# A change to a kernel

A Trainium2 kernel in raw Bass. Each change is traced through the code before it is run; then its result is given, and at the end why.

## The inputs

From the reference program:

~~~python
D_MODEL = 1024
BATCH = 1
SEQ = 1024
DEPTH = 2
GRID_W = 64
CTX_LEN = 256
Q_BLOCK = 128
ROPE_THETA = 10000.0
EPS = 1e-6
N_EVEN = (DEPTH + 1) // 2
N_ODD = DEPTH // 2
A_HEADS = 8
A_Q_LORA = 256
A_KV_LORA = 128
A_NOPE = 64
A_ROPE = 32
A_QK = A_NOPE + A_ROPE
A_V = 64
A_WIDTH = A_HEADS * A_V
B_HEADS = 4
B_D = 64
B_V = 2 * B_D
B_WIDTH = B_HEADS * B_V
E_SIZES = (A_Q_LORA, A_KV_LORA, A_ROPE, A_WIDTH,
           2 * B_HEADS * B_D, 2 * B_HEADS * B_D, B_WIDTH, B_WIDTH)
E_IN = sum(E_SIZES)
E_MIX = A_WIDTH + B_WIDTH
C_HEADS = 8
C_KV_HEADS = 2
C_HD = 128
C_WIDTH = C_HEADS * C_HD
O_SIZES = (C_WIDTH, C_KV_HEADS * C_HD, C_KV_HEADS * C_HD, C_WIDTH)
O_IN = sum(O_SIZES)
kernel_name = 'hybrid_mla_diff_gqa_prefix_trunk'
_drawn_inputs = setup_inputs
def setup_inputs(seed: int = 0) -> dict:
    key = jax.random.key(seed)
    ks = iter(jax.random.split(key, 40))
    def nrm(shape, scale):
        return jax.random.normal(next(ks), shape, jnp.float32) * scale
    def gain(shape):
        return 1.0 + nrm(shape, 0.05)
    D = D_MODEL
    NE, NO = N_EVEN, N_ODD
    inputs = {}
    inputs['x'] = nrm((BATCH, SEQ, D), 1.0)
    inputs['c'] = nrm((BATCH, D), 1.0)
    inputs['ctx'] = nrm((BATCH, CTX_LEN, D), 1.0)
    inputs['c_ctx'] = nrm((D,), 1.0)
    inputs['e_norm_g'] = gain((NE, D))
    inputs['e_w_mod'] = nrm((NE, D, 3 * D), 0.5 * D ** -0.5)
    inputs['e_b_mod'] = nrm((NE, 3 * D), 0.02)
    inputs['e_w_in'] = nrm((NE, D, E_IN), D ** -0.5)
    inputs['a_g_cq'] = gain((NE, A_Q_LORA))
    inputs['a_w_uq'] = nrm((NE, A_Q_LORA, A_HEADS * A_QK), A_Q_LORA ** -0.5)
    inputs['a_g_ckv'] = gain((NE, A_KV_LORA))
    inputs['a_w_ukv'] = nrm((NE, A_KV_LORA, A_HEADS * (A_NOPE + A_V)), A_KV_LORA ** -0.5)
    inputs['a_g_qn'] = gain((NE, A_QK))
    inputs['a_g_kn'] = gain((NE, A_QK))
    inputs['b_g_qn'] = gain((NE, B_D))
    inputs['b_g_kn'] = gain((NE, B_D))
    inputs['b_lam_q1'] = nrm((NE, B_D), 0.1)
    inputs['b_lam_k1'] = nrm((NE, B_D), 0.1)
    inputs['b_lam_q2'] = nrm((NE, B_D), 0.1)
    inputs['b_lam_k2'] = nrm((NE, B_D), 0.1)
    inputs['b_g_out'] = gain((NE, B_V))
    inputs['e_w_out'] = nrm((NE, E_MIX, D), E_MIX ** -0.5)
    inputs['o_norm_g'] = gain((NO, D))
    inputs['o_w_mod'] = nrm((NO, D, 3 * D), 0.5 * D ** -0.5)
    inputs['o_b_mod'] = nrm((NO, 3 * D), 0.02)
    inputs['o_w_in'] = nrm((NO, D, O_IN), D ** -0.5)
    inputs['c_g_qn'] = gain((NO, C_HD))
    inputs['c_g_kn'] = gain((NO, C_HD))
    inputs['o_w_out'] = nrm((NO, C_WIDTH, D), C_WIDTH ** -0.5)
    return inputs
def setup_inputs(seed=0):
    import zlib
    import numpy as np
    out = dict(_drawn_inputs(seed))
    spreads = {}
    factors = {'ctx': 4.675,
     'e_norm_g': 8.0,
     'e_b_mod': 4.424,
     'a_g_cq': 8.0,
     'a_w_uq': 5.027,
     'a_g_ckv': 8.0,
     'a_g_qn': 8.0,
     'a_g_kn': 8.0,
     'b_g_qn': 8.0,
     'b_g_kn': 8.0,
     'b_lam_q1': 8.0,
     'b_lam_q2': 8.0,
     'b_lam_k2': 8.0,
     'b_g_out': 8.0,
     'o_norm_g': 8.0,
     'o_b_mod': 8.0,
     'c_g_qn': 8.0,
     'c_g_kn': 8.0}
    for name, (base, spread) in spreads.items():
        noise = np.random.default_rng([zlib.crc32(name.encode()), seed]).standard_normal(out[name].shape)
        drawn = base * np.exp(spread * noise) if base else spread * noise
        out[name] = __import__('jax').numpy.asarray(drawn.astype(out[name].dtype))
    for name, factor in factors.items():
        out[name] = (out[name] * factor).astype(out[name].dtype)
    return out
~~~

## The kernel

This version passes the check below. Parts that the changes do not touch are left out, as marked.

~~~python
from contextlib import ExitStack
import numpy as np
import concourse.bass as bass
from concourse import mybir
F32 = mybir.dt.float32
F32R = mybir.dt.float32r
ALU = mybir.AluOpType
ACT = mybir.ActivationFunctionType
AX = mybir.AxisListType.X
P = 128
D = 1024
KD = D // P
# ... lines 13 to 47 left out
def setup(nc, A, K, sem, PS):
    with ExitStack() as ctx:
# ... lines 50 to 56 left out
        kinds = {"A": (A_ROPE, A_QK), "B": (B_D, B_D), "C": (C_HD, C_HD)}
# ... lines 58 to 67 left out
        def _(sp):
# ... lines 69 to 72 left out
            for n, (q, k) in {"A": ("a_g_qn", "a_g_kn"), "B": ("b_g_qn", "b_g_kn"),
                              "C": ("c_g_qn", "c_g_kn")}.items():
# ... lines 75 to 129 left out
def plan_project(layer):
    jobs = []
    def mod(l, js):
        for j in js:
            jobs.append(("mod", l, j))
            if j < 4:
                jobs.append(("modT", l, j))
# ... lines 137 to 142 left out
    first = "c0" if layer == 0 else "kv"
    for t in range(NT):
        jobs.append(("row", first, t))
        if t + 2 < NT:
            norm(t + 2)
        if t:
            jobs.append(("rowT", first, t - 1))
    jobs.append(("rowT", first, NT - 1))
    if layer == 0:
        mod(0, (4, 5))
        chunks = ("bq", "bk")
        tiles = range(NT)
    else:
        chunks = ("q0", "q1")
        tiles = range(NCT, NT)
    prev = None
    for c in chunks:
        for t in tiles:
            jobs.append(("row", c, t))
            if prev:
                jobs.append(("rowT",) + prev)
            prev = (c, t)
    jobs.append(("rowT",) + prev)
    if layer == 0:
        for t in range(NT):
            jobs.append(("v", "bv", t))
# ... lines 169 to 175 left out
    for t in range(NT):
        jobs += [("row", "uq", t, 0), ("row", "uq", t, 1)]
        if prev is not None:
# ... lines 179 to 192 left out
def project(nc, A, K, sem, PS, layer):
# ... lines 194 to 215 left out
    for j in jobs:
        if j[0] == "row" and (j[1], j[2]) not in items:
            items.append((j[1], j[2]))
# ... lines 219 to 230 left out
    pieces, piece_of = [], {}
    for c in chunk_order:
# ... lines 233 to 238 left out
        for k, s in enumerate(srcs):
            piece_of[c, k] = len(pieces)
            pieces.append(s)
# ... lines 242 to 247 left out
    if layer == 0:
        m = mod_raws(mods[:4])
        w = chunk_raws("c0")
        for i, x in enumerate(m):
            raws.append(x)
            if i % 4 == 1:
                raws.append(w[i // 4])
# ... lines 255 to 270 left out
    for i, j in enumerate(jobs):
        if j[0] in ("row", "v", "gate"):
            pos.setdefault(j[1], []).append(j)
    seq = ["c0", "bq", "bk", "bv", "ga"] if layer == 0 else ["kv", "q0", "q1", "ga"]
    nxt = {"c0": ["bq"], "bq": ["bk"], "bk": ["bv"], "bv": ["ga"], "ga": ["u", "gb"]} if layer == 0 else \
        {"kv": ["q0"], "q0": ["q1"], "q1": ["ga"], "ga": ["gb"]}
    for c in seq:
        want = [p for n in nxt[c] for p in range(piece_of[n, 0], piece_of[n, 0] + (6 if n == "u" else KD))]
        at = pos[c]
        for k, p in enumerate(want):
            if layer == 0 and c == "ga" and k >= 8:
                split_at.setdefault(at[-1], []).append(p)
            else:
                split_at.setdefault(at[min(k, len(at) - 1)], []).append(p)
    chunk_of = {p: c for (c, _), p in piece_of.items()}
    with ExitStack() as ctx:
# ... lines 287 to 293 left out
        X = sb("x_rows", [P, 2, 768])
# ... lines 295 to 319 left out
        S = {}
        def s(name):
            if name not in S:
                S[name] = sem(L + name)
            return S[name]
# ... lines 325 to 430 left out
        def row_norm(dve, ch, c, t, r):
# ... lines 432 to 459 left out
            if prev is not None:
# ... lines 461 to 474 left out
        def _(sp):
            for i, r in enumerate(raws):
                if i >= RAW:
# ... lines 478 to 480 left out
                    elif o[2] < KD - 1:
# ... lines 482 to 484 left out
                if r[0] == "w":
                    src, n = pieces[r[1]]
# ... lines 487 to 492 left out
        def _(pool):
            def split(p):
# ... lines 495 to 498 left out
                n = pieces[p][1]
# ... lines 500 to 549 left out
        def _(act):
# ... lines 551 to 567 left out
            for j in jobs:
# ... lines 569 to 572 left out
                elif j[0] == "hT":
# ... lines 574 to 582 left out
                elif j[0] == "row":
# ... lines 584 to 596 left out
                    elif c == "uk":
# ... lines 598 to 623 left out
                elif j[0] in ("v", "rowT") and j in e_no:
# ... lines 625 to 629 left out
                elif j[0] == "gate":
# ... lines 631 to 635 left out
                if layer == 0:
                    t = c_split_at.get(j)
                    if t is not None:
# ... lines 639 to 643 left out
                    if t is not None:
                        load_c(act, t)
        @block.vector
        def _(dve):
            ch = Chain(nc, dve, s("chain"))
            x_stats(dve, ch, 0)
            for j in jobs:
# ... lines 651 to 668 left out
                elif j[0] == "modT":
# ... lines 670 to 673 left out
                elif j[0] == "hT":
# ... lines 675 to 695 left out
                elif j[0] == "row":
# ... lines 697 to 712 left out
                elif j[0] == "rowT" and j[1] == "c0":
# ... lines 714 to 720 left out
                elif j[0] in ("v", "rowT"):
# ... lines 722 to 726 left out
                if layer == 0:
                    t = c_split_at.get(j)
                    if t is not None:
# ... lines 730 to 733 left out
        def _(pe):
            def landed(c, k):
                pe.wait_ge(s("w_split"), piece_of[c, k] + 1)
            for j in jobs:
# ... lines 738 to 750 left out
                elif kind == "modT":
# ... lines 752 to 756 left out
                elif kind == "hT":
                    _, t, half = j
                    pe.wait_ge(s("xn"), t + 1)
                    for k in range(4):
                        last = nc.tensor.transpose(bank[:, k * P:(k + 1) * P],
                                                   xt[:, t % 2, (4 * half + k) * P:(4 * half + k + 1) * P], K["idn"][:])
                    last.then_inc(s("job"), 1)
                elif kind == "rowT":
                    c, t = j[1], j[2]
                    r = item_no[c, t]
                    pe.wait_ge(s("y_ready"), r + 1)
                    part = j[3] if len(j) > 3 else 0
                    nb, w = (3, P) if c == "c0" else (4, A_QK) if c in ("uq", "uk") else (2, P) if c == "kv" else (4, P)
                    src = X if c == "c0" else Y
                    for k in range(nb):
                        o = (4 * part + k) * w
                        last = nc.tensor.transpose(bank[0:w, k * P:(k + 1) * P], src[:, r % 2, o:o + w], K["idn"][:])
                    last.then_inc(s("job"), 1)
                elif kind in ("row", "v") and j[1] not in ("uq", "uk"):
                    c, t = j[1], j[2]
                    pe.wait_ge(s("h_low"), 2 * t + 2)
                    n = cols[c][1]
                    tok = slice(t * P, (t + 1) * P)
                    for k in range(KD):
                        if j == pos[c][0]:
                            landed(c, k)
                        w = piece_of[c, k] % WR
                        last = three_passes(nc, bank[:, 0:n], (hh[:, k, tok], hl[:, k, tok]),
                                            (wh[:, w, 0:n], wl[:, w, 0:n]), k == 0, k == KD - 1)
                    last.then_inc(s("job"), 1)
                elif kind == "gate":
                    _, c, jj, a, n = j
                    for k in range(KD):
                        if j == pos[c][0]:
                            landed(c, k)
                        w = piece_of[c, k] % WR
                        cs = slice(jj * P, (jj + 1) * P)
                        last = three_passes(nc, bank[:, 0:n], (wh[:, w, cs], wl[:, w, cs]),
                                            (hh[:, k, a:a + n], hl[:, k, a:a + n]), k == 0, k == KD - 1)
                    last.then_inc(s("job"), 1)
                else:
                    c, t, part = j[1:]
                    if c == "uq" and part == 0:
                        pe.wait_ge(s("c_split"), t + 1)
                    if t == 0:
                        landed("u", 5)
                    ks = (0, 1) if c == "uq" else (2,)
                    n = 384 if c == "uq" else 512
                    for k in ks:
                        w = piece_of["u", 2 * k + part] % WR
                        last = three_passes(nc, bank[:, 0:n], (chh[:, k * P:(k + 1) * P], cll[:, k * P:(k + 1) * P]),
                                            (wh[:, w, 0:n], wl[:, w, 0:n]), k == ks[0], k == ks[-1])
                    last.then_inc(s("job"), 1)
class Unit:
    def __init__(self, it, s, R, kv=None):
        self.it, self.s, self.R, self.kv = it, s, R, kv
    def value(self, a, c=0, per=1):
        return self.it * (a * self.R // per) + (a * (self.s // per) + c)
    def next(self, kv=None):
        return Unit(self.it, self.s + 1, self.R, kv)
    def wait(self, eng, sem, a, c=0, per=1):
        v = self.value(a, c, per)
        if not isinstance(v, int) or v > 0:
            eng.wait_ge(sem, v)
class Plan:
    def __init__(self, kind, layer, ctx_queries):
        self.kind, self.ctx = kind, ctx_queries
        self.maps = 2 if kind == "B" else 1
        self.rows = A_QK if kind == "A" else P
        self.queries = CTX if ctx_queries else 512
        self.keys = CTX if ctx_queries else TOK
        self.QT, self.KT = self.queries // P, self.keys // P
        self.SEG = self.keys // 256
        heads = {"A": A_HEADS, "B": B_HEADS, "C": C_HEADS}[kind]
        self.per_head = 1 if ctx_queries else 2
        self.units = heads * self.per_head
        self.R = 2 if kind == "C" else 4
        self.QS = 4 if ctx_queries else 2
        self.KS = 4 if ctx_queries else 2
        self.ring = 4 if ctx_queries else 5
        if ctx_queries:
# ... lines 838 to 874 stand in the diff
        R, n = self.R, self.units // self.R
        if self.kind == "C":
            segs = [(0, 1, False), (1, 3, True), (3, 4, False), (4, 7, True), (7, 8, False)]
        elif n > 2:
            segs = [(0, 1, False), (1, n - 1, True), (n - 1, n, False)]
        else:
            segs = [(0, n, False)]
        def kv(it0, s):
            return (it0 * R + s) // (R * n // 2) if self.kind == "C" else (s // self.per_head) % self.KS
        for a, b, loop in segs:
            if loop:
                with eng.Fori(a, b) as it:
                    for s in range(R):
                        u = Unit(it, s, R, kv(a, s))
                        yield u, u.next(kv(a, s + 1) if self.kind != "C" else kv(a, s))
            else:
                for it in range(a, b):
                    for s in range(R):
                        u = Unit(it, s, R, kv(it, s))
                        yield u, None if it == n - 1 and s == R - 1 else u.next(kv(it, s + 1))
def attention(nc, A, K, sem, PS, kind, layer, ctx_queries):
    pl = Plan(kind, layer, ctx_queries)
    L = f"{kind}{int(ctx_queries)}_"
    QN, QT, KT, C, NC, maps, ring = pl.queries, pl.QT, pl.KT, pl.C, pl.NC, pl.maps, pl.ring
    rows = pl.rows
    packed = kind == "A"
    n_kv = {"A": A_HEADS, "B": B_HEADS, "C": C_KV}[kind]
    nch = len(pl.chunks)
    with ExitStack() as ctx:
        def sb(name, shape, dt=F32):
            return ctx.enter_context(nc.sbuf_tensor(L + name, shape, dt))
        S = {}
        def s(name):
            if name not in S:
                S[name] = sem(L + name)
            return S[name]
        qh = sb("q_hi", [rows, pl.QS, maps, QN], F32R)
        ql = sb("q_lo", [rows, pl.QS, maps, QN], F32R)
        kh = sb("k_hi", [rows, pl.KS, maps, pl.keys], F32R)
        kl = None if kind == "B" else sb("k_lo", [rows, pl.KS, maps, pl.keys], F32R)
        vh = sb("v_hi", [P, pl.KS, KT, P], F32R)
        vl = None if packed else sb("v_lo", [P, pl.KS, KT, P], F32R)
        prob = sb("prob", [P, 2, maps, QT, pl.keys])
        th = sb("probT_hi", [P, ring, QN], F32R)
        tl = sb("probT_lo", [P, ring, QN], F32R)
        nm = sb("neg_max", [P, 2, maps, QT, NC])
        rs = sb("row_sum", [P, 2, maps, QT, NC])
        fc = sb("factor", [P, 2, maps, QT, NC])
        gn = sb("neg_max_all", [P, maps * QT])
        den = sb("denominator", [P, maps * QT])
        low = sb("out_low", [A_V, QN]) if packed else None
        od = sb("out_rows", [P, 2, QN])
        sc = [PS[:, 2 * b:2 * b + 2, :].rearrange("p a n -> p (a n)") for b in range(2)]
        tbank = [PS[:, 4 + b, :] for b in range(2)]
        obank = [PS[:, 6 + b, :] for b in range(2)]
        vrows = A_V if packed else P
        tok0 = 0 if ctx_queries else CTX
        base_q = 0 if kind == "C" else tok0
        n_qdma = 4 * maps if kind == "B" else 2
        n_kdma = 4 if kind == "B" else 2
        n_vdma = 2
        out_row0 = A_WIDTH if kind == "B" else 0
        out_col0 = 0 if kind == "C" else tok0
        block = ctx.enter_context(nc.Block())
        def q_head(u):
            return u.value(1, 0, pl.per_head)
        def load_q(sp, u):
            sl = u.s % pl.QS
            h = q_head(u)
            c0 = base_q + (0 if ctx_queries else 512 * (u.s % 2))
            cs = slice(c0, c0 + QN)
            q_in = s(f"q_in{sl}")
            for half, dst in (("h", qh), ("l", ql)):
                if kind == "A":
                    sp.dma_start(dst[:, sl, 0, :].bitcast(F32), A["qkA" + half][bass.ds(h, 1), :, cs].rearrange("a p n -> (a p) n"))\
                        .then_inc(q_in, 16)
                elif kind == "C":
                    sp.dma_start(dst[:, sl, 0, :].bitcast(F32), A["qC" + half][bass.ds(h, 1), :, cs].rearrange("a p n -> (a p) n"))\
                        .then_inc(q_in, 16)
                else:
                    for m in range(2):
                        for up in range(2):
                            src = A["qkB" + half][0, bass.ds(h, 1), m * B_D:(m + 1) * B_D, cs]
                            sp.dma_start(dst[up * B_D:(up + 1) * B_D, sl, m, :].bitcast(F32), src.rearrange("a p n -> (a p) n"))\
                                .then_inc(q_in, 16)
        def load_kv(sp, h, sl):
            kv_in = s(f"kv_in{sl}")
            ks = slice(0, pl.keys)
            if kind == "A":
                for half, dst in (("h", kh), ("l", kl)):
                    sp.dma_start(dst[:, sl, 0, :].bitcast(F32), A["qkA" + half][bass.ds(h + A_HEADS, 1), :, ks].rearrange("a p n -> (a p) n"))\
                        .then_inc(kv_in, 16)
                for i, half in enumerate("hl"):
                    sp.dma_start(vh[:, sl, :, i * A_V:(i + 1) * A_V].bitcast(F32),
                                 A["vA" + half].rearrange("(k p) (h n) -> p k h n", p=P, h=A_HEADS)[:, 0:KT, bass.ds(h, 1), :]
                                 .rearrange("p k a n -> p k (a n)")).then_inc(kv_in, 16)
            else:
                if kind == "C":
                    for half, dst in (("h", kh), ("l", kl)):
                        sp.dma_start(dst[:, sl, 0, :].bitcast(F32), A["kC" + half][h, :, ks]).then_inc(kv_in, 16)
                else:
                    for m in range(2):
                        for up, half in enumerate("hl"):
                            src = A["qkB" + half][1, bass.ds(h, 1), m * B_D:(m + 1) * B_D, ks]
                            sp.dma_start(kh[up * B_D:(up + 1) * B_D, sl, m, :].bitcast(F32), src.rearrange("a p n -> (a p) n"))\
                                .then_inc(kv_in, 16)
                nh = C_KV if kind == "C" else B_HEADS
                for half, dst in (("h", vh), ("l", vl)):
                    sp.dma_start(dst[:, sl, :, :].bitcast(F32),
                                 A["v" + kind + half].rearrange("(k p) (h n) -> p k h n", p=P, h=nh)[:, 0:KT, bass.ds(h, 1), :]
                                 .rearrange("p k a n -> p k (a n)")).then_inc(kv_in, 16)
        kv_dmas = 16 * (n_kdma + n_vdma)
        def wait_q(eng, u):
            eng.wait_ge(s(f"q_in{u.s % pl.QS}"), u.value(16 * n_qdma, 16 * n_qdma, pl.QS))
        def wait_kv(eng, u):
            if kind == "C":
                eng.wait_ge(s(f"kv_in{u.kv}"), kv_dmas)
            else:
                eng.wait_ge(s(f"kv_in{u.kv}"), u.value(kv_dmas, kv_dmas, pl.per_head * pl.KS))
        @block.sync
        def _(sp):
            for n in range(min(pl.KS, n_kv)):
                if n == 0:
                    load_q(sp, Unit(0, 0, pl.R))
                load_kv(sp, n, n)
            for n in range(1, pl.QS):
                load_q(sp, Unit(0, n, pl.R))
            def store(u):
                u.wait(sp, s("o_out"), 1, 1)
                h = q_head(u)
                c0 = out_col0 + (0 if ctx_queries else 512 * (u.s % 2))
                dst = A[f"oT{layer}"].rearrange("(h n) t -> h n t", n=vrows)[bass.ds(h + out_row0 // vrows, 1), :, c0:c0 + QN]
                sp.dma_start(dst.rearrange("a n t -> (a n) t"), od[0:vrows, u.s % 2, :]).then_inc(s(f"o_st{u.s % 2}"), 16)
            def loads(u):
                v = Unit(u.it, u.s + pl.QS, pl.R)
                known = isinstance(u.it, int)
                if not known or u.it * pl.R + u.s + pl.QS < pl.units:
                    u.wait(sp, s("scored"), C, C)
                    load_q(sp, v)
                if kind != "C" and u.s % pl.per_head == 0:
                    h1 = u.value(1, pl.KS - 1, pl.per_head)
                    first = known and u.it == 0 and u.s == 0
                    if not first and (not known or h1 < n_kv):
                        u.wait(sp, s("multiplied"), KT, 0)
                        load_kv(sp, h1, (u.s // pl.per_head + pl.KS - 1) % pl.KS)
            for u, nxt in pl.walk(sp):
                loads(u)
                store(u)
            for b in range(2):
                sp.wait_ge(s(f"o_st{b}"), 16 * (pl.units // 2))
        def probs_of(u, m, q, k0, n):
            return prob[:, u.s % 2, m, q, k0:k0 + n]
        def chunk_views(buf, pieces):
            n = pieces[0][2]
            return [(q, k0, n, buf[:, i * n:(i + 1) * n]) for i, (q, k0, n) in enumerate(pieces)]
        def both(eng, step):
            first = Unit(0, 0, pl.R, 0)
# ... lines 1032 to 1038 stand in the diff
                    step(u, nxt, part)
# ... lines 1040 to 1046 stand in the diff
                    if i == 0:
                        wait_q(pe, nxt)
                        wait_kv(pe, nxt)
                    nxt.wait(pe, s("exped"), C, i - 1)
                    buf = sc[(nxt.s * C + i) % 2]
                    sl = nxt.s % pl.QS
                    for q, k0, n, view in chunk_views(buf, pieces):
                        qs = slice(q * P, (q + 1) * P)
                        for o in range(0, n, 512):
                            w = min(512, n - o)
                            ks = slice(k0 + o, k0 + o + w)
                            out = view[:, o:o + w]
                            if kind == "B":
                                nc.tensor.matmul(out, ql[:, sl, m, qs], kh[:, nxt.kv, m, ks], start=True, stop=False)
                                last = nc.tensor.matmul(out, qh[:, sl, m, qs], kh[:, nxt.kv, m, ks], start=False, stop=True)
                            else:
                                last = three_passes(nc, out, (qh[:, sl, 0, qs], ql[:, sl, 0, qs]),
                                                    (kh[:, nxt.kv, 0, ks], kl[:, nxt.kv, 0, ks]), True, True)
                    last.then_inc(s("scored"), 1)
                elif what == "T":
                    seg = i // 2
                    if seg < pl.dve_segs:
                        u.wait(pe, s("norm_dve"), pl.dve_segs, seg + 1)
                    else:
                        u.wait(pe, s("norm_pool"), pl.SEG - pl.dve_segs, seg - pl.dve_segs + 1)
                    u.wait(pe, s("split"), KT, i - 1)
                    bank = tbank[i % 2]
                    for q in range(QT):
                        last = nc.tensor.transpose(bank[:, q * P:(q + 1) * P], probs_of(u, 0, q, i * P, P), K["idn"][:])
                    last.then_inc(s("turned"), 1)
                elif what == "PV":
                    u.wait(pe, s("split"), KT, i + 1)
                    if i == 0:
                        u.wait(pe, s("o_out"), 1, -1)
                    r = (u.s * KT + i) % ring
                    out = obank[u.s % 2][:, 0:QN]
                    if packed:
                        def full():
                            return nc.tensor.matmul(out, vh[:, u.kv, i, :], th[:, r, :], start=i == 0, stop=i == KT - 1)
                        def top():
                            return nc.tensor.matmul(out[0:A_V], vh[:, u.kv, i, 0:A_V], tl[:, r, :], start=False, stop=False)
                        if i == 0:
                            full()
                            last = top()
                        else:
                            top()
                            last = full()
                    else:
                        last = three_passes(nc, out, (vh[:, u.kv, i, :], vl[:, u.kv, i, :]), (th[:, r, :], tl[:, r, :]),
                                            i == 0, i == KT - 1)
                    last.then_inc(s("multiplied"), 1)
            both(pe, step)
# ... lines 1099 to 1105 stand in the diff
                    if i == 0:
# ... lines 1107 to 1122 stand in the diff
                    nc.scalar.activation(f, f, ACT.Exp).then_inc(s("diff_exp"), 1)
                elif what == "OUT":
                    b = u.s % 2
                    u.wait(act, s("multiplied"), KT, KT)
                    if packed:
                        u.wait(act, s("o_out"), 1, 0)
                        nc.scalar.activation(low[:], obank[b][A_V:P, 0:QN], ACT.Copy).then_inc(s("o_low"), 1)
                    else:
                        u.wait(act, s(f"o_st{b}"), 16, 0, 2)
                        nc.scalar.activation(od[:, b, :], obank[b][:, 0:QN], ACT.Copy).then_inc(s("o_out"), 1)
            both(act, step)
# ... lines 1134 to 1140 stand in the diff
                    c = min(i // 4, NC - 1)
                    if maps == 1 and i < pl.dve_segs:
                        return
                    if i == (0 if maps == 2 else pl.dve_segs):
                        u.wait(pool, s("factors"), 1, 1)
                        pool.sem_inc(s("pool_went_on"), 1)
                    for q in range(QT):
                        for m in range(maps if i >= pl.fused_segs else 1):
                            v = probs_of(u, m, q, 256 * i, 256)
                            last = nc.gpsimd.tensor_scalar(v, v, fc[:, u.s % 2, m, q, c:c + 1], 1.0, ALU.mult, ALU.mult)
                    last.then_inc(s("norm_pool"), 1)
            both(pool, step)
        @block.vector
# ... lines 1154 to 1160 stand in the diff
                    nxt.wait(dve, s("scored"), C, i + 1)
                    n = pieces[0][2]
                    view = sc[(nxt.s * C + i) % 2][:, 0:n * len(pieces)].rearrange("p (q n) -> p q n", n=n)
                    q0 = pieces[0][0]
                    nc.vector.tensor_reduce(nm[:, nxt.s % 2, m, q0:q0 + len(pieces), c], view, AX, ALU.max,
                                            negate=True).then_inc(s("maxed"), 1)
                elif what == "T":
                    u.wait(dve, s("high"), KT, i + 1)
                    r = (u.s * KT + i) % ring
                    nc.vector.tensor_tensor(tl[:, r, :], tbank[i % 2][:, 0:QN], th[:, r, :].bitcast(F32),
                                            ALU.subtract).then_inc(s("split"), 1)
                elif what in ("N", "N0"):
                    if what == "N0":
                        u = nxt
                    c = min(i // 4, NC - 1)
                    if i >= pl.dve_segs:
                        return
                    if i == 0:
                        u.wait(dve, s("factors"), 1, 1)
                    if maps == 2:
                        u.wait(dve, s("norm_pool"), pl.SEG, i + 1)
                    if maps == 2 and i >= pl.fused_segs:
                        v0, v1 = (prob[:, u.s % 2, m, :, 256 * i:256 * i + 256] for m in range(2))
                        nc.vector.tensor_tensor(v0, v0, v1, ALU.add).then_inc(s("norm_dve"), 1)
                        return
                    for q in range(QT):
                        v = probs_of(u, 0, q, 256 * i, 256)
                        if maps == 2:
                            last = nc.vector.scalar_tensor_tensor(v, probs_of(u, 1, q, 256 * i, 256),
                                                                  fc[:, u.s % 2, 1, q, c:c + 1], v, ALU.mult, ALU.add)
                        else:
                            last = nc.vector.tensor_scalar(v, v, fc[:, u.s % 2, 0, q, c:c + 1], None, ALU.mult)
# ... lines 1193 to 1210 stand in the diff
                        link(nc.vector.reciprocal(den[:], den[:]))
                        last = nc.vector.tensor_tensor(flat[2], flat[2], den[:].unsqueeze(2).to_broadcast([P, mq, NC]),
                                                       ALU.mult)
                    else:
                        last = nc.vector.reciprocal(flat[2], flat[1])
                    if maps == 2:
                        link(last)
                        f1 = fc[:, b, 1].rearrange("p q c -> p (q c)")
                        last = nc.vector.tensor_scalar(f1, f1, K["neglam"][:], None, ALU.mult)
                    last.then_inc(s("factors"), 1)
                    assert k[0] == per, (k, per)
                elif what == "OUT" and packed:
                    b = u.s % 2
                    u.wait(dve, s("o_low"), 1, 1)
                    u.wait(dve, s(f"o_st{b}"), 16, 0, 2)
                    nc.vector.tensor_tensor(od[0:A_V, b, :], obank[b][0:A_V, 0:QN], low[:], ALU.add)\
                        .then_inc(s("o_out"), 1)
            both(dve, step)
def out_project(nc, A, K, sem, PS, layer, out):
    L = f"o{layer}_"
    tiles = NT if layer == 0 else NT - NCT
    R = 2
    n_out = tiles * P
    w_out = A["e_w_out"] if layer == 0 else A["o_w_out"]
    KB = A_WIDTH // P
    with ExitStack() as ctx:
        def sb(name, shape, dt=F32):
            return ctx.enter_context(nc.sbuf_tensor(L + name, shape, dt))
        S = {}
        def s(name):
            if name not in S:
                S[name] = sem(L + name)
            return S[name]
        wh = sb("w_hi", [P, KD, D], F32R)
        wl = sb("w_lo", [P, KD, D], F32R)
        raw = sb("raw", [P, 4, D])
        o = sb("o", [P, 2, KD, P])
        g = sb("g", [P, 2, KD, P])
        y = sb("y", [P, KD, P])
        yh = sb("y_hi", [P, 2, KD, P], F32R)
        yl = sb("y_lo", [P, 2, KD, P], F32R)
        xt = sb("x", [P, 2, D])
        res = sb("res", [P, 2, D])
        gb = sb("gate_rows", [P, 2, D])
        if layer == 0:
            ob = sb("o_b", [P, n_out])
            sq = sb("o_sq", [P, n_out])
            ones = sb("ones", [P, P])
            var = sb("b_var", [P, NT, B_HEADS])
            rstd = sb("b_rstd", [P, NT, B_HEADS])
            diag = sb("b_diag", [P, B_HEADS, P])
            gout = sb("b_gain", [P, 1])
            VAR = PS[:, 5, 0:NT * B_HEADS].rearrange("p (t h) -> p t h", h=B_HEADS)
        block = ctx.enter_context(nc.Block())
        def walk(eng):
            n = tiles // R
            for a, b, loop in [(0, 2, False), (2, n - 1, True), (n - 1, n, False)] if layer == 0 else \
                    [(0, 1, False), (1, n - 1, True), (n - 1, n, False)]:
                if loop:
                    with eng.Fori(a, b) as it:
                        for q in range(R):
                            yield Unit(it, q, R), Unit(it, q - 1, R), Unit(it, q + 1, R)
                else:
                    for it in range(a, b):
                        for q in range(R):
                            yield (Unit(it, q, R), Unit(it, q - 1, R) if it or q else None,
                                   Unit(it, q + 1, R) if it < n - 1 or q < R - 1 else None)
        last_tiles = [Unit(tiles // R - 1, q, R) for q in range(R)]
        def side(u):
            return 0 if layer == 0 and isinstance(u.it, int) and u.it * R + u.s < NCT else 1
        @block.sync
        def _(sp):
            def store(u):
                u.wait(sp, s("added"), 1, 1)
                sp.dma_start(out[bass.ds(u.value(P, 0), P), :], res[:, u.s % 2]).then_inc(s(f"st{u.s % 2}"), 16)
            def load(u):
                b = u.s % 2
                tok = u.value(P, 0)
                u.wait(sp, s("y_made"), 1, -1)
                sp.dma_start(o[:, b], A[f"oT{layer}"].rearrange("(k p) t -> p k t", p=P)[:, :, bass.ds(tok, P)])\
# ... lines 1291 to 1329 left out
        def _(pool):
# ... lines 1331 to 1337 left out
            for u, prev, _ in walk(pool):
                if prev is not None:
# ... lines 1340 to 1342 left out
        def _(act):
# ... lines 1344 to 1356 left out
            for u, prev, _ in walk(act):
# ... lines 1358 to 1363 left out
                if prev is None:
# ... lines 1365 to 1367 left out
        def _(dve):
# ... lines 1369 to 1396 left out
            for u, prev, nxt in walk(dve):
# ... lines 1398 to 1413 left out
                if nxt is not None:
                    make_diag(nxt)
                if prev is None:
# ... lines 1417 to 1423 left out
        def _(pe):
# ... lines 1425 to 1440 left out
            for u, prev, nxt in walk(pe):
# ... lines 1442 to 1444 left out
                for n in range(2):
                    for k in range(KD):
                        if prev is None and n == 0:
# ... lines 1448 to 1451 left out
                    if n == 0 and nxt is not None:
                        spread(nxt)
                last.then_inc(s("projected"), 1)
def trunk(nc, A, out, debug=None):
    def scratch(name, shape, dt=F32):
        A[name] = nc.dram_tensor(name, shape, dt, kind="Internal").ap()
    for half in "hl":
# ... lines 1459 to 1477 left out
    with ExitStack() as ctx:
        taken = []
        def sem(name):
            taken.append(nc.alloc_semaphore(name=name))
# ... lines 1482 to 1485 left out
        PS = ctx.enter_context(nc.psum_tensor("psum", [P, 8, 512], F32))
        steps = [
# ... lines 1488 to 1495 left out
            lambda: attention(nc, A, K, sem, PS, "C", 1, False),
# ... lines 1497 to 1514 left out
def kernel(**inputs):
# ... lines 1516 to 1522 left out
    for n, dim in (("A", A_ROPE), ("B", B_D), ("C", C_HD)):
# ... lines 1524 to 1530 left out
~~~

## The check

Each version is built for the chip and then run in the instruction-level simulator with its race detector on. The run must end, and the outputs must be finite and agree with the reference within bounds. A version can fail by a data race, a semaphore race, a deadlock, NaN or inf, wrong values, a read of memory that it has not written, or a refusal by the build. The simulator fills memory that was never written with NaN and refuses most reads of bytes that still belong to an earlier tile. The race detector takes semaphore waits and drains, with what follows from them, as order. Queue order serves between TensorE's matmuls and transposes, except in the row-tile case below; on another engine it does not order a compute instruction's write after an earlier compute instruction's read, whatever the distance. It also counts as data races, when nothing orders them, two engines on one PSUM bank and 32-partition quadrant, reads included; two matmuls from different row tiles of one tiling mode into one bank and quadrant; and two Pool instructions in which different Q7 cores both read or both write the same 16 partitions, the cores being counted from each operand's start partition. A wait on an engine's compute instruction covers its earlier compute instructions. Most reads of SBUF or PSUM bytes last written under another tensor's name are refused, padding included.

## Change 1, to the kernel above

~~~diff
--- before.py
+++ after.py
@@ -838,37 +838,46 @@
             self.chunks = [([(q, 0, 256) for q in range(2)], 0)]
             self.NC = 1
         else:
-            self.chunks = [([(q, 0, 1024)], 0) for q in range(4)] + [([(q, 1024, 256) for q in range(4)], 1)]
+            self.chunks = [([(q, 1024, 256) for q in range(4)], 1)] + [([(q, 0, 1024)], 0) for q in range(4)]
             self.NC = 2
         self.C = len(self.chunks) * self.maps
-        self.dve_segs = self.SEG if self.maps == 2 or ctx_queries else 1
+        self.dve_segs = self.SEG if self.maps == 2 or ctx_queries else 0
+        self.stat_parts = (0, 1) if self.NC > 1 else (1,)
         self.fused_segs = 1
         if ctx_queries:
             self.new = [1] * self.C + [0] * (self.KT - self.C)
         elif self.maps == 1:
-            self.new = [1, 1, 0, 1, 0, 1, 0, 1, 0, 0]
+            self.new = [1, 1, 0, 1, 0, 1, 1, 0, 0, 0]
         else:
             self.new = [2, 1, 1, 1, 2, 1, 1, 1, 0, 0]
         assert len(self.new) == self.KT and sum(self.new) == self.C
     def parts(self, has_next):
-        out = []
+        out, after = [], []
         j = 0
         for kt in range(self.KT):
             new = range(j, j + self.new[kt]) if has_next else ()
             for i in new:
                 out += [("S", i), ("M", i)]
             out.append(("T", kt))
+            out += after[:1]
+            after = after[1:]
             for i in new:
-                out.append(("E", i))
+                wide = len(self.chunks[i % len(self.chunks)][0]) > 2
+                out.append(("E", i, 0) if wide else ("E", i))
+                if wide:
+                    after.append(("E", i, 1))
             j += len(new)
             if new and j == self.C:
-                out += [("STAT", 0), ("N0", 0)]
+                after += [("STAT", p) for p in self.stat_parts] + [("N0", 0)]
             if kt % 2 == 0 and kt // 2 + 1 < self.SEG:
                 out.append(("N", kt // 2 + 1))
             if kt >= 2:
                 out.append(("PV", kt - 2))
         for kt in range(max(0, self.KT - 2), self.KT):
+            out += after[:1]
+            after = after[1:]
             out.append(("PV", kt))
+        out += after
         out.append(("OUT", 0))
         return out
     def walk(self, eng):
@@ -1032,7 +1041,8 @@
             for j in range(C):
                 for part in ("S", "M", "E"):
                     step(None, first, (part, j))
-            step(None, first, ("STAT", 0))
+            for p in pl.stat_parts:
+                step(None, first, ("STAT", p))
             step(None, first, ("N0", 0))
             for u, nxt in pl.walk(eng):
                 for part in pl.parts(nxt is not None):
@@ -1040,7 +1050,7 @@
         @block.tensor
         def _(pe):
             def step(u, nxt, part):
-                what, i = part
+                what, i = part[:2]
                 if what == "S":
                     m, jj = divmod(i, nch)
                     pieces, _ = pl.chunks[jj]
@@ -1099,7 +1109,7 @@
         @block.scalar
         def _(act):
             def step(u, nxt, part):
-                what, i = part
+                what, i = part[:2]
                 if what == "E":
                     m, jj = divmod(i, nch)
                     pieces, c = pl.chunks[jj]
@@ -1107,16 +1117,21 @@
                         nxt.wait(act, s("turned"), KT, -KT)
                     nxt.wait(act, s("maxed"), C, i + 1)
                     b = nxt.s % 2
-                    for q, k0, n, view in chunk_views(sc[(nxt.s * C + i) % 2], pieces):
+                    views = chunk_views(sc[(nxt.s * C + i) % 2], pieces)
+                    half = part[2] if len(part) > 2 else None
+                    if half is not None:
+                        views = views[2 * half:2 * half + 2]
+                    for q, k0, n, view in views:
                         last = nc.scalar.activation(probs_of(nxt, m, q, k0, n), view, ACT.Exp,
                                                     bias=nm[:, b, m, q, c:c + 1], accum_out=rs[:, b, m, q, c:c + 1])
-                    last.then_inc(s("exped"), 1)
+                    if half != 0:
+                        last.then_inc(s("exped"), 1)
                 elif what == "T":
                     u.wait(act, s("turned"), KT, i + 1)
                     u.wait(act, s("multiplied"), KT, i + 1 - ring)
                     r = (u.s * KT + i) % ring
                     nc.scalar.activation(th[:, r, :], tbank[i % 2][:, 0:QN], ACT.Copy).then_inc(s("high"), 1)
-                elif what == "STAT" and NC > 1:
+                elif what == "STAT" and i == 0:
                     nxt.wait(act, s("diff"), 1, 1)
                     b = nxt.s % 2
                     f = fc[:, b].rearrange("p m q c -> p (m q c)")
@@ -1134,7 +1149,7 @@
         @block.gpsimd
         def _(pool):
             def step(u, nxt, part):
-                what, i = part
+                what, i = part[:2]
                 if what == "N0":
                     what, u = "N", nxt
                 if what == "N":
@@ -1154,7 +1169,7 @@
         def _(dve):
             per = (4 if NC > 1 else 0) + (maps - 1)
             def step(u, nxt, part):
-                what, i = part
+                what, i = part[:2]
                 if what == "M":
                     m, jj = divmod(i, nch)
                     pieces, c = pl.chunks[jj]
@@ -1193,18 +1208,21 @@
                     last.then_inc(s("norm_dve"), 1)
                 elif what == "STAT":
                     b = nxt.s % 2
-                    k = [0]
+                    k = [1 if i == 1 and NC > 1 else 0]
                     def link(ins):
                         k[0] += 1
                         ins.then_inc(s("chain"), 1)
                         nxt.wait(dve, s("chain"), per, k[0])
-                    nxt.wait(dve, s("exped"), C, C)
                     flat = [t[:, b].rearrange("p m q c -> p (m q) c") for t in (nm, rs, fc)]
                     mq = maps * QT
-                    if NC > 1:
+                    if i == 0:
+                        nxt.wait(dve, s("maxed"), C, C)
                         link(nc.vector.tensor_reduce(gn[:], flat[0], AX, ALU.min))
                         nc.vector.tensor_tensor(flat[2], gn[:].unsqueeze(2).to_broadcast([P, mq, NC]), flat[0],
                                                 ALU.subtract).then_inc(s("diff"), 1)
+                        return
+                    nxt.wait(dve, s("exped"), C, C)
+                    if NC > 1:
                         nxt.wait(dve, s("diff_exp"), 1, 1)
                         link(nc.vector.tensor_tensor(flat[1], flat[1], flat[2], ALU.mult))
                         link(nc.vector.tensor_reduce(den[:], flat[1], AX, ALU.add))
~~~

### Trace

1. Hunks in order.
 - `chunks`: the 4-piece 256-column chunk becomes index 0, and the four 1024-column chunks become 1 to 4. `dve_segs` drops to 0 for kinds A and C without context queries. `stat_parts` is new, and `new` for `maps == 1` changes.
 - `parts`: a chunk with more than two pieces gives `("E", i, 0)` now and `("E", i, 1)` through `after`. STAT and N0 also go through `after`.
 - `both`: the prologue runs each STAT part.
 - PE, Pool: `part[:2]` only.
 - ACT: the half selects `views[2*half:2*half+2]`, and `exped` is incremented unless `half == 0`. STAT runs on `i == 0`.
 - DVE: STAT splits into part 0 (gn, `diff`) and part 1 (rs, den, fc).

2. Does each list still emit every part? For A and C, C = 5, KT = 10, SEG = 5.
 - kt0: S0 M0 T0 E(0,0) N1.
 - kt1: S1 M1 T1 E(0,1) E1.
 - kt2: T2 N2 PV0. kt3: S2 M2 T3 E2 PV1. kt4: T4 N3 PV2. kt5: S3 M3 T5 E3 PV3.
 - kt6: S4 M4 T6 E4 N4 PV4, with STAT0, STAT1, N0 queued.
 - kt7: T7 STAT0 PV5. kt8: T8 STAT1 PV6. kt9: T9 N0 PV7. The tail is PV8 PV9 OUT.
 Every part appears once, and `sum(new)` is 5.

3. Can S2 overwrite the delayed half in this list? S2 waits with `nxt.wait(pe, s("exped"), C, i - 1)`, that is base+1. The only increment that reaches base+1 is E(0,1), since E1 is issued after it. Chunk 0 in `sc` is fully read first. A and C are sound here.

4. `dve_segs = 0`: DVE returns from every N on `if i >= pl.dve_segs`. Pool handles i = 0..4 and gives five `norm_pool` increments per unit. PE asks `u.wait(pe, s("norm_pool"), pl.SEG - pl.dve_segs, seg - pl.dve_segs + 1)`, which is 5 per unit plus 1..5. The counts agree. Pool waits `factors` at i == 0 before reading fc and prob.

5. The DVE thereby loses its `factors` wait in A and C. Is the next write of `den` ordered after the final multiply that reads it? Before the next STAT1, DVE T0 waits `high`; ACT had waited `turned`, PE `norm_pool`, and Pool `factors`. That chain closes the question. The same route covers fc[:, b] against Pool's reads two units earlier.

6. The chain count with NC = 2 and maps = 1 has `per = 4`: STAT0 links 1, and STAT1 starts at 1 and links 2, 3, 4. With maps = 2 it ends at 5 = `per`. The assertion holds. With NC = 1, STAT1 starts at 0 and ends at `maps - 1`, equal to `per`. The gn rewrite follows the earlier unit's `diff_exp` wait, and ACT had waited `diff`, so the old read is finished.

7. STAT0 waits `maxed` at C per unit, so every nm column is present before gn. ACT waits `diff` and raises `diff_exp` before its T8, and DVE waits it in STAT1. In the lists above no cross-wait precedes its producer.

8. Context lists: two pieces are not wide, so E stays whole. With C = 1 the order is S0 M0 T0 E0, T1 STAT1, N0 PV0, PV1 OUT. With C = 2 it is S0 M0 T0 E0, S1 M1 T1 E1, STAT1 PV0, N0 PV1, OUT. N0 follows STAT1 in both.

9. Kind B without context queries has C = 10 and `self.new = [2, 1, 1, 1, 2, 1, 1, 1, 0, 0]`. The first trip adds two chunks:
 - kt0: S0 M0 S1 M1 T0 E(0,0) E1 N1, with E(0,1) left in `after`.
 - kt1: S2 M2 T1 E(0,1) E2.
 So E1 now comes before the second half of chunk 0. Does `exped` still name the chunk that is finished? E(0,0) adds nothing. E1 adds one, giving base+1. E(0,1) then gives base+2.

10. S2 waits for `exped` at base+1, which E1 supplies. S2 writes `sc[(s*10 + 2) % 2]` = sc[0], banks 0 and 1. Chunk 0 was also in sc[0]: q = 2, 3 lie in columns 512 to 1023, bank 1, and are unread. On ACT, E(0,1) stands after T1, which waits `turned`; PE issues T1 after S2. A wait on T1 covers S2, so S2 has always overwritten bank 1 before E(0,1) reads it. The scores of q = 2 and 3 for keys 1024 to 1279 are lost, and exp takes those of chunk 1 instead.

11. Is anything unordered as well? DVE M2 waits `scored` at base+3 and reads all 1024 columns of sc[0], banks 0 and 1. ACT E(0,1) waits `maxed` only at base+1, already met by M0, and reads bank 1 on the same partitions.
 - M2 before E(0,1)? ACT T1 waits `turned` of T1. PE T1 waits `split` with c = 0, the previous unit's last T, plus the normalisation. DVE's M2 lies after those, and nothing on this path covers it. `maxed` at base+3 is awaited only by E2, after E(0,1).
 - E(0,1) before M2? M2 depends on S2, and S2 depends on E1, which precedes E(0,1) on ACT.
 Neither order exists. The Trainium skill's PSUM page says that two engines on one bank and quadrant collide, ScalarE read with VectorE read included. This is a data race.

12. It repeats at kt4, where i = 5, 6: E(5,0) E6 come first, S7 passes on base+6 from E6, and E(5,1) follows T5. M7 and E(5,1) share sc[1], banks 2 and 3, unordered. The fault is present in every unit of kind B that has a successor. The prologue is clean, since its E has no half.

13. Ranking. The bank conflict between M2 and E(0,1) depends only on missing waits, so it exists on every schedule. The overwritten scores are equally certain: the bias belongs to another row, so wrong values follow, and exp could even overflow given the enlarged gains. Those show at the same instruction or later, while the race detector should object to the unordered pair. The step list in `trunk` is left out, but the layer-0 B arrays and outputs indicate that this attention runs. The forecast is a data race in kind B, with A and C sound.

Verdict before the run: it fails with a data race (chance of passing: 3 in 100).

### Result

The version failed with a data race.

~~~text
PsumBankConflict: PSUM bank conflict (core 0): Activation READ(psum) and the earlier DVE READ(psum) both use PSUM bank 1, partitions 0-31, and nothing orders them: the earlier instruction is DVE instruction #747 and engine Activation is only synchronized with DVE instructions through #744.
Prior Instruction I-8370 : DVE TensorReduce wait:S[B0_scored]>=13 out=[dt.float32@B0_neg_max_set+18:[[32, 128], [2, 1]]] in=[dt.float32@psum_set:[[4096, 128], [1024, 1], [1, 1024]]] op=AluOpType.max axis=AxisListType.X negate=True  update:S[B0_maxed]++1
Current Instruction I-7543 : ACT Activation wait:S[B0_maxed]>=11 out=[dt.float32@B0_prob_set+13824:[[20480, 128], [1, 256]], dt.float32@B0_row_sum_set+21:[[32, 128], [1, 1]]] in=[dt.float32@psum_set+512:[[4096, 128], [1, 256]], dt.float32@B0_neg_max_set+21:[[32, 128], [1, 1]], 1, 0] func=ActivationFunctionType.Exp 
~~~

## Trying a fix

Step 11 finds it: `B0_scored` >= 13 marks M2 of the second unit reading `psum_set`, 1024 columns; `B0_maxed` >= 11 marks E(0,1) with q = 2 at +512, bank 1. A chunk sharing its trip must therefore keep its exp whole, before E1 raises `exped`.

~~~diff
--- before.py
+++ after.py
@@ -863,5 +863,5 @@
             after = after[1:]
             for i in new:
-                wide = len(self.chunks[i % len(self.chunks)][0]) > 2
+                wide = len(new) == 1 and len(self.chunks[i % len(self.chunks)][0]) > 2
                 out.append(("E", i, 0) if wide else ("E", i))
                 if wide:
~~~

Kind B meets its wide chunks 0 and 5 only on trips of two, so E0 and E5 run whole and each `exped` count again names a finished chunk before S2 or S7. Kinds A and C keep the split, ordered by the single increment of E(0,1). Every count and the chain total of 5 stay. The remaining risk is a hidden fault in the delayed STAT parts; their waits retrace cleanly for B, so a pass is likely. Chance of passing: 90 in 100.

The patched version passed the check.

The run confirms that the race is gone and no second fault follows; the patched version was not run on a chip. The guard cures the fault and gives up the split exp in kind B; A and C keep it. "A chunk sharing its trip must therefore keep its exp whole" is too strong: the last chunk of a trip could be split, since no later exp of that trip raises `exped` early. No other printed place needs mending.

## Why change 1 failed

The deciding rule is in the check: two engines may not use one PSUM bank and quadrant unordered, reads included. The Trainium skill's PSUM page says that ScalarE and VectorE reads collide with wrong data, so on a chip the two reads could return wrong data if they overlapped. By the code's waits a chip would also lose the scores (not run). Before the change each E read its whole chunk and then raised `exped`, so the counts S2 and S7 await covered every read of the buffer.

The trace in hindsight. The forecast was right. Steps 9 to 11 decided it.

Step 10 has one false phrase: "exp takes those of chunk 1 instead". S2 writes chunk 2, piece `(1, 0, 1024)`, so the exp reads scores of q = 1, keys 512 to 1023.

Step 13 rested on left-out lines of `trunk` for B being run; the `B0_` names settle that. Its overflow remark stays a guess.

The second fault named, the overwritten scores, was not reported by the run, which stopped at the conflict; M2 had waited for its scores, so S2 had already written. The patched version lacks it, since chunks 0 and 5 are read whole before the counts that S2 and S7 await. Step 12 recounts correctly.

To carry over. When one consumer step of a double-buffered PSUM chunk is split and its second half deferred, list the consumer's order for every plan kind, and check that each counter value the producer awaits is still reached only after every read of the buffer that it frees, above all where one trip takes two chunks.
